# A change to a kernel

A Trainium2 kernel in raw Bass. Each change is traced through the code before it is run; then its result is given, and at the end why.

## The inputs

From the reference program:

~~~python
D_MODEL = 1024
BATCH = 1
SEQ = 4096
DEPTH = 2
N_A_LAYERS = DEPTH // 2
N_B_LAYERS = DEPTH - N_A_LAYERS
POOL_WINDOWS = (2, 4, 8, 16)
N_POOL_GROUPS = len(POOL_WINDOWS)
POOL_GROUP = D_MODEL // N_POOL_GROUPS
MAX_POOL = max(POOL_WINDOWS)
HEAD_DIM = 64
N_Q_HEADS = D_MODEL // HEAD_DIM
N_KV_HEADS = 4
Q_PER_KV = N_Q_HEADS // N_KV_HEADS
WINDOW = 128
BLOCK = 128
ROPE_THETA = 10000.0
N_GROUPS = 4
EXPERTS_PER_GROUP = 8
N_EXPERTS = N_GROUPS * EXPERTS_PER_GROUP
TOP_K_IN_GROUP = 2
D_EXPERT = 512
PLE_DIM = 256
EPS = 1e-6
kernel_name = 'yoco_pool_swa_sink_hier_moe_ple'
_drawn_inputs = setup_inputs
def setup_inputs(seed: int = 0) -> dict:
    key = jax.random.key(seed)
    ks = jax.random.split(key, 32)
    f32 = jnp.float32
    def nrm(k, shape, scale):
        return jax.random.normal(k, shape, f32) * scale
    D = D_MODEL
    QD = N_Q_HEADS * HEAD_DIM
    KD = N_KV_HEADS * HEAD_DIM
    positions = (jnp.arange(SEQ, dtype=jnp.int32)[None, :]
                 + jax.random.randint(ks[2], (BATCH, 1), 0, 1024, dtype=jnp.int32))
    return {
        'x': nrm(ks[0], (BATCH, SEQ, D), 1.0),
        'p': nrm(ks[1], (DEPTH, BATCH, SEQ, PLE_DIM), 1.0),
        'positions': positions,
        'g_mix': 1.0 + nrm(ks[3], (DEPTH, D), 0.05),
        'g_ffn': 1.0 + nrm(ks[4], (DEPTH, D), 0.05),
        'pool_w': nrm(ks[5], (N_A_LAYERS, N_POOL_GROUPS, POOL_GROUP, POOL_GROUP), POOL_GROUP ** -0.5),
        'pool_scale': 1.0 + nrm(ks[6], (N_A_LAYERS, D), 0.1),
        'g_kv': 1.0 + nrm(ks[7], (D,), 0.05),
        'w_k': nrm(ks[8], (D, KD), D ** -0.5),
        'w_v': nrm(ks[9], (D, KD), D ** -0.5),
        'w_q': nrm(ks[10], (N_B_LAYERS, D, QD), D ** -0.5),
        'w_o': nrm(ks[11], (N_B_LAYERS, QD, D), QD ** -0.5),
        'sinks': nrm(ks[12], (N_B_LAYERS, N_Q_HEADS), 0.5),
        'w_group_router': nrm(ks[13], (DEPTH, D, N_GROUPS), D ** -0.5),
        'b_group_router': nrm(ks[14], (DEPTH, N_GROUPS), 0.01),
        'w_expert_router': nrm(ks[15], (DEPTH, D, N_EXPERTS), D ** -0.5),
        'b_expert_router': nrm(ks[16], (DEPTH, N_EXPERTS), 0.01),
        'w_exp_gate': nrm(ks[17], (DEPTH, N_EXPERTS, D, D_EXPERT), D ** -0.5),
        'w_exp_up': nrm(ks[18], (DEPTH, N_EXPERTS, D, D_EXPERT), D ** -0.5),
        'w_exp_down': nrm(ks[19], (DEPTH, N_EXPERTS, D_EXPERT, D), D_EXPERT ** -0.5),
        'g_ple': 1.0 + nrm(ks[20], (DEPTH, D), 0.05),
        'w_ple_gate': nrm(ks[21], (DEPTH, D, D), D ** -0.5),
        'w_ple_up': nrm(ks[22], (DEPTH, PLE_DIM, D), 0.5 * PLE_DIM ** -0.5),
        'g_final': 1.0 + nrm(ks[23], (D,), 0.05),
    }
def setup_inputs(seed=0):
    import zlib
    import numpy as np
    out = dict(_drawn_inputs(seed))
    spreads = {}
    factors = {'g_kv': 4.008,
     'sinks': 24.594,
     'b_group_router': 3.15,
     'b_expert_router': 2.951,
     'g_ple': 5.188}
    for name, (base, spread) in spreads.items():
        noise = np.random.default_rng([zlib.crc32(name.encode()), seed]).standard_normal(out[name].shape)
        drawn = base * np.exp(spread * noise) if base else spread * noise
        out[name] = __import__('jax').numpy.asarray(drawn.astype(out[name].dtype))
    for name, factor in factors.items():
        out[name] = (out[name] * factor).astype(out[name].dtype)
    return out
~~~

## The kernel

This version passes the check below. Parts that the changes do not touch are left out, as marked.

~~~python
from contextlib import ExitStack
import numpy as np
import concourse.bass as bass
from concourse import mybir
F32 = mybir.dt.float32
BF16 = mybir.dt.bfloat16
I32 = mybir.dt.int32
U32 = mybir.dt.uint32
ALU = mybir.AluOpType
ACT = mybir.ActivationFunctionType
AX_X = mybir.AxisListType.X
P = 128
D = 1024
T = 4096
NT = T // P
KD = D // P
WINDOWS = (2, 4, 8, 16)
POOL_GROUP = D // len(WINDOWS)
TAIL = max(WINDOWS)
HEAD = 64
NQ = 16
NKV = 4
KVW = NKV * HEAD
NGRP = 4
EPG = 8
NE = NGRP * EPG
NLOG = NGRP + NE
F = 512
KF = F // P
PLE = 256
KPLE = PLE // P
EPS = 1e-6
NEG = -1.0e30
# ... lines 34 to 40 stand in the diff
        return
    eng.wait_ge(sem, value)
class Mem:
    def __init__(self, nc, tag, stack):
        self.nc, self.tag, self.stack = nc, tag, stack
        stack.enter_context(nc.cleanup_on_exit())
    def sb(self, name, shape, dt=F32):
        return self.stack.enter_context(self.nc.sbuf_tensor(f"{self.tag}_{name}", shape, dt))
    def ps(self, name, shape, dt=F32):
        return self.stack.enter_context(self.nc.psum_tensor(f"{self.tag}_ps_{name}", shape, dt))
    def sem(self, name):
        return self.nc.alloc_semaphore(f"{self.tag}_{name}")
    def sems(self, names):
        return [self.sem(n) for n in names.split()]
def row(vec):
    n = vec.shape[0]
    return vec.rearrange("(o n) -> o n", o=1).to_broadcast([P, n])
def mm3(pe, out, lhs_hi, lhs_lo, rhs_hi, rhs_lo, first, last):
    pe.matmul(out, lhs_hi, rhs_hi, start=first, stop=False)
    pe.matmul(out, lhs_hi, rhs_lo, start=False, stop=False)
    return pe.matmul(out, lhs_lo, rhs_hi, start=False, stop=last)
def constants_phase(nc, C):
    with ExitStack() as stack:
        m = Mem(nc, "cst", stack)
        keep = m.sb("keep", [P, 4, P])
        count = m.sb("count", [P, P])
        inv_count = m.sb("inv_count", [P, 4, P])
        filled, masked, band_ready = m.sems("filled masked band_ready")
        block = stack.enter_context(nc.Block())
        @block.gpsimd
        def _(pool):
            pool.memset(C.ident[:], 0.0).then_inc(filled, 1)
# ... lines 73 to 109 left out
        def _(dve):
            dve.wait_ge(masked, 17)
            dve.tensor_copy(C.ident_bf[:], C.ident[:]).then_inc(band_ready, 1)
# ... lines 113 to 117 left out
            dve.tensor_tensor(inv_count[:], inv_count[:], keep[:], ALU.mult).then_inc(band_ready, 1)
            dve.wait_ge(band_ready, 7)
            for g, w in enumerate(WINDOWS):
                dve.scalar_tensor_tensor(out=C.band[:, g, :], in0=keep[:, g, :], scalar=1.0 / w, in1=C.ident[:],
                                         op0=ALU.mult, op1=ALU.subtract).then_inc(band_ready, 1)
                dve.tensor_tensor(C.band_first[:, g, :], inv_count[:, g, :], C.ident[:],
                                  ALU.subtract).then_inc(band_ready, 1)
def load_router(nc, sp, A, m_wr, m_bias, layer, loaded):
    with nc.allow_non_contiguous_dma(reason="router columns, once"):
        sp.dma_start(m_wr[:, :, 0:NGRP],
                     A["w_group_router"][layer].rearrange("(k p) n -> p k n", p=P)).then_inc(loaded, 16)
        sp.dma_start(m_wr[:, :, NGRP:NLOG],
                     A["w_expert_router"][layer].rearrange("(k p) n -> p k n", p=P)).then_inc(loaded, 16)
        sp.dma_start(m_bias[:, 0:NGRP], row(A["b_group_router"][layer])).then_inc(loaded, 16)
        sp.dma_start(m_bias[:, NGRP:NLOG], row(A["b_expert_router"][layer])).then_inc(loaded, 16)
def pool_phase(nc, A, C):
    with ExitStack() as stack:
# ... lines 135 to 152 left out
        ps_pool = m.ps("pool", [P, KD, P])
        ps_mix = m.ps("mix", [P, D])
        ps_T = m.ps("T", [P, KD, P])
        ps_log = m.ps("log", [P, 512])
        loaded, folded, w_ready = m.sems("loaded folded w_ready")
        x_loaded, h1_stored, row_stored = ([m.sem(f"{n}{u}") for u in (0, 1)] for n in ("x_ld", "h1_st", "row_st"))
        ssx_done, msx_done, rsx_done, xn_done, pool_done, pooled_done, mix_done, h1_done = m.sems(
            "ssx_done msx_done rsx_done xn_done pool_done pooled_done mix_done h1_done")
        ssh_done, msh_done, rsh_done, hn_done, hi_done, lo_done, T_done, hnT_done, log_done, logits_done = m.sems(
            "ssh_done msh_done rsh_done hn_done hi_done lo_done T_done hnT_done log_done logits_done")
# ... lines 163 to 167 left out
        zeros_done, spare_filled = m.sems("zeros_done spare_filled")
        block = stack.enter_context(nc.Block())
        def steps(eng, step):
            step(0, 0, True, False)
            step(1, 1, True, True)
            with eng.Fori(1, NT // 2) as i:
# ... lines 174 to 177 left out
        def _(sp):
# ... lines 179 to 185 left out
            def step(t, u, mixer, router, more=True):
# ... lines 187 to 190 left out
                if router:
                    sp.wait_ge(lo_done, t)
                    sp.dma_start(row_t[t - 1], hrow[v][:]).then_inc(row_stored[v], 16)
                if mixer:
                    sp.wait_ge(h1_done, t + 1)
                    sp.dma_start(h1_t[t], h1[u][:]).then_inc(h1_stored[u], 16)
                    sp.dma_start(spare_t[t + (MAX_TILES + 1 - NT)], zeros[:]).then_inc(spare_filled, 16)
# ... lines 198 to 200 left out
            with sp.Fori(1, NT // 2 - 1) as i:
# ... lines 202 to 223 left out
        def _(act):
            def step(t, u, mixer, router):
# ... lines 226 to 229 left out
                if mixer:
# ... lines 231 to 235 left out
                    act.activation(xn[u][:], x[u][:], ACT.Copy, scale=rsx[:, u:u + 1]).then_inc(xn_done, 1)
                if router:
                    act.wait_ge(hn_done, t)
                    wait(act, row_stored[v], done(t - 3, v) if not isinstance(t, int) or t >= 3 else 0)
                    act.activation(hrow[v][:, 0:D], hn[v][:], ACT.Copy).then_inc(hi_done, 1)
                if mixer:
                    act.wait_ge(pool_done, t + 1)
                    wait(act, mix_done, t)
                    act.activation(pooled[:], ps_pool[:], ACT.Copy).then_inc(pooled_done, 1)
            steps(act, step)
        @block.vector
        def _(dve):
            dve.wait_ge(loaded, 16 * 8)
            for k in range(KD):
                g = k * P // POOL_GROUP
                dve.scalar_tensor_tensor(out=wpool[:, k, :], in0=wpool[:, k, :], scalar=g_mix[:, k:k + 1],
                                         in1=scale_row[:, g * POOL_GROUP:(g + 1) * POOL_GROUP],
                                         op0=ALU.mult, op1=ALU.mult).then_inc(w_ready, 1)
            def step(t, u, mixer, router):
                v = 1 - u
                if router:
                    dve.wait_ge(ssh_done, t)
                    dve.tensor_scalar(msh[:, v:v + 1], ssh[:, v:v + 1], 1.0 / D, EPS, ALU.mult, ALU.add).then_inc(msh_done, 1)
                if mixer:
                    dve.wait_ge(ssx_done, t + 1)
                    dve.tensor_scalar(msx[:, u:u + 1], ssx[:, u:u + 1], 1.0 / D, EPS, ALU.mult, ALU.add).then_inc(msx_done, 1)
                if router:
                    dve.wait_ge(rsh_done, t)
                    wait(dve, T_done, t - 2)
                    dve.scalar_tensor_tensor(out=hn[v][:], in0=h1[v][:], scalar=rsh[:, v:v + 1], in1=g_ffn[:],
                                             op0=ALU.mult, op1=ALU.mult).then_inc(hn_done, 1)
                    dve.wait_ge(hi_done, t)
                    dve.wait_ge(hn_done, t)
                    dve.tensor_tensor(hrow[v][:, D:2 * D], hn[v][:], hrow[v][:, 0:D], ALU.subtract).then_inc(lo_done, 1)
# ... lines 270 to 272 left out
                if mixer:
                    dve.wait_ge(mix_done, t + 1)
                    wait(dve, h1_stored[u], done(t - 2, u) if not isinstance(t, int) or t >= 2 else 0)
                    dve.tensor_tensor(h1[u][:], ps_mix[:], x[u][:], ALU.add).then_inc(h1_done, 1)
                if router:
                    dve.wait_ge(log_done, t)
                    dve.tensor_tensor(C.logits[:, bass.ds(t - 1, 1), :].rearrange("p a b -> p (a b)"), ps_log[:, 0:NLOG], bias[:],
# ... lines 280 to 282 left out
        def _(pe):
            pe.wait_ge(w_ready, KD)
            def step(t, u, mixer, router):
                v = 1 - u
                if mixer:
                    pe.wait_ge(xn_done, t + 1)
                    wait(pe, pooled_done, t)
                    first = isinstance(t, int) and t == 0
# ... lines 291 to 320 left out
def route_phase(nc, C, layer):
    with ExitStack() as stack:
        m = Mem(nc, f"rt{layer}", stack)
# ... lines 324 to 330 left out
        el = m.sb("el", [P, NT, NE])
# ... lines 332 to 336 left out
        one_hot = [m.sb(f"one_hot{c}", [P, NT, NE]) for c in (0, 1)]
        both = m.sb("both", [P, NT, NE])
        total = m.sb("total", [P, NT, NE])
        scan = [m.sb(f"scan{c}", [P, NT, NE]) for c in (0, 1)]
        tiles_i = m.sb("tiles_i", [P, NE], I32)
        tiles_f = [m.sb(f"tiles_f{c}", [P, NE]) for c in (0, 1, 2)]
        ends_f = m.sb("ends_f", [P, NE + 1])
# ... lines 344 to 351 left out
        is_hi = [m.sb(f"is_hi{c}", [P, B, MAX_TILES], BF16) for c in (0, 1)]
        token = [m.sb(f"token{c}", [P, B, 2, MAX_TILES], BF16) for c in (0, 1)]
        part = m.sb("part", [P, 2, MAX_TILES])
        ps_before = m.ps("before", [P, NT, NE])
        ps_total = m.ps("total", [P, NT, NE])
        ps_token = m.ps("token", [P, 512])
        s, e_in, e_out, ranked, summed, hot_done, token_done = m.sems(
            "dve_step exp_in exp_out ranked summed hot_done token_done")
# ... lines 360 to 367 left out
        def _(pe):
            pe.wait_ge(ranked, 1)
            for h in (0, 1):
                tt = slice(h * NT // 2, (h + 1) * NT // 2)
# ... lines 372 to 374 left out
            for b in range(2 * NT // B):
                pe.wait_ge(hot_done, b + 1)
                for j in range(B):
                    mm = pe.matmul(ps_token[:, 0:2 * MAX_TILES], is_lo[b % 2][:, j, :],
                                   token[b % 2][:, j, :, :].rearrange("p a b -> p (a b)"),
                                   start=b == 0 and j == 0, stop=b == 2 * NT // B - 1 and j == B - 1)
                mm.then_inc(token_done, 1)
        @block.vector
        def _(dve):
# ... lines 384 to 397 left out
            dve.tensor_tensor(ex[:], gl[:, :, 0:NGRP], gmax[:, :, 0:1].to_broadcast([P, NT, NGRP]),
                              ALU.subtract).then_inc(e_in, 1)
# ... lines 400 to 402 left out
            link(dve.tensor_scalar(pen[:], pen[:], -NEG, NEG, ALU.mult, ALU.add))
# ... lines 404 to 412 left out
            dve.tensor_tensor(ediff[:], emax[:, :, 1], emax[:, :, 0], ALU.subtract).then_inc(e_in, 1)
            for c in (0, 1):
                link(dve.tensor_copy(esel[:, c, :], eidx[:, :, c]))
                link(dve.tensor_tensor(one_hot[c][:], C.iota[:, 0:NE].unsqueeze(1).to_broadcast([P, NT, NE]),
                                       esel[:, c, :].unsqueeze(2).to_broadcast([P, NT, NE]), ALU.is_equal))
# ... lines 418 to 422 left out
            link(dve.tensor_tensor(den[:], den[:], esum[:], ALU.mult))
            link(dve.reciprocal(C.gates[:, 0, :], den[:]))
            link(dve.tensor_tensor(C.gates[:, 1, :], C.gates[:, 0, :], ediff[:], ALU.mult))
# ... lines 426 to 442 left out
            while step < NE:
                dve.tensor_copy(tiles_f[1 - b][:, 0:step], tiles_f[b][:, 0:step])
                link(dve.tensor_tensor(tiles_f[1 - b][:, step:NE], tiles_f[b][:, step:NE], tiles_f[b][:, 0:NE - step], ALU.add))
                b, step = 1 - b, 2 * step
            link(dve.memset(ends_f[:, 0:1], 0.0))
            link(dve.tensor_copy(ends_f[:, 1:NE + 1], tiles_f[b][:]))
            link(dve.tensor_copy(C.ends[:], ends_f[0:1, :]))
            link(dve.tensor_tensor(scan[a][:], scan[a][:], total[:], ALU.subtract))
            link(dve.tensor_tensor(scan[a][:], scan[a][:], ps_before[:], ALU.add))
            link(dve.scalar_tensor_tensor(out=scan[a][:], in0=ends_f[:, 0:NE].unsqueeze(1).to_broadcast([P, NT, NE]),
                                          scalar=float(P), in1=scan[a][:], op0=ALU.mult, op1=ALU.add))
            for c in (0, 1):
                link(dve.tensor_tensor(scan[1 - a][:], scan[a][:], one_hot[c][:], ALU.mult))
                link(dve.reduce_sum(slot_f[:, c, :], scan[1 - a][:], axis=AX_X))
            link(dve.tensor_copy(slot_i[:], slot_f[:]))
            link(dve.tensor_scalar(slot_f[:], slot_f[:], float(P), None, ALU.add))
            link(dve.tensor_copy(C.slot_row[:], slot_f[:]))
            flat = slot_i[:].rearrange("p c t -> p (c t)")
            link(dve.tensor_scalar(lo_i[:], flat, P - 1, None, ALU.bitwise_and))
            link(dve.tensor_scalar(hi_i[:], flat, 7, None, ALU.arith_shift_right))
            link(dve.tensor_copy(lo_f[:], lo_i[:]))
            link(dve.tensor_copy(hi_f[:], hi_i[:]))
            for b8 in range(2 * NT // B):
                w = b8 % 2
                cols = slice(b8 * B, (b8 + 1) * B)
                wait(dve, token_done, b8 - 1)
                t0 = b8 * B % NT
                dve.tensor_tensor(is_lo[w][:], C.iota[:].unsqueeze(1).to_broadcast([P, B, P]),
                                  lo_f[:, cols].unsqueeze(2).to_broadcast([P, B, P]), ALU.is_equal)
                link(dve.tensor_tensor(is_hi[w][:], C.iota[:, 0:MAX_TILES].unsqueeze(1).to_broadcast([P, B, MAX_TILES]),
                                       hi_f[:, cols].unsqueeze(2).to_broadcast([P, B, MAX_TILES]), ALU.is_equal))
                dve.tensor_scalar(token[w][:, :, 0, :], is_hi[w][:], C.lane[:, 0:1], None, ALU.mult)
                link(dve.tensor_tensor(token[w][:, :, 1, :], is_hi[w][:],
                                       C.iota[:, t0:t0 + B].unsqueeze(2).to_broadcast([P, B, MAX_TILES]), ALU.mult))
                dve.sem_inc(hot_done, 1)
            dve.wait_ge(token_done, 2 * NT // B)
            link(dve.tensor_copy(part[:].rearrange("p a b -> p (a b)"), ps_token[:, 0:2 * MAX_TILES]))
            link(dve.scalar_tensor_tensor(out=part[:, 0, :], in0=part[:, 1, :], scalar=float(P), in1=part[:, 0, :],
                                          op0=ALU.mult, op1=ALU.add))
            link(dve.tensor_copy(C.slot_token[:], part[:, 0, :]))
# ... lines 483 to 489 stand in the diff
        xrow = m.sb("xrow", [P, 2 * D], BF16)
        xT = m.sb("xT", [P, 2, KD, P], BF16)
        silu = m.sb("silu", [P, F])
        a32 = m.sb("a32", [P, F])
        a = m.sb("a", [P, 2, F], BF16)
# ... lines 495 to 509 stand in the diff
        block = stack.enter_context(nc.Block())
# ... lines 511 to 542 stand in the diff
                with act.Fori(first, end) as k:
                    act.wait_ge(gate_mm, k + 1)
                    act.activation(silu[:], ps_gate[:], ACT.Silu).then_inc(silu_done, 1)
                    store(k - 1, y_stored)
# ... lines 547 to 567 stand in the diff
                pool.sem_inc(token_seen, 1)
                pool.indirect_dma_start(xrow[:], None, C.hn_rows, bass.IndirectOffsetOnAxis(ap=token[:, 0:1], axis=0)).then_inc(gathered, 16)
            def tiles(e):
                first, end = bounds(pool, e)
                with pool.Fori(first, end) as k:
                    pool.wait_ge(xT_mm, k + 1)
                    gather(k + 1)
# ... lines 575 to 611 stand in the diff
                pe.wait_ge(gathered, 16 * k + 16)
                for h in (0, 1):
# ... lines 614 to 645 stand in the diff
def split_weights(nc, C, tag, gains, jobs):
    depth = 4
    with ExitStack() as stack:
        m = Mem(nc, tag, stack)
        width = max(job[2].shape[1] for job in jobs)
        raw = [m.sb(f"raw{i}", [P, width]) for i in range(depth)]
        raw_loaded = [m.sem(f"raw_loaded{i}") for i in range(depth)]
        gain_loaded, gain_done, hi_done, lo_done = m.sems("gain_loaded gain_done hi_done lo_done")
        block = stack.enter_context(nc.Block())
        @block.sync
        def _(sp):
            with nc.allow_non_contiguous_dma(reason="one gain per partition, once"):
                for vec, _, gain in gains:
                    sp.dma_start(gain, vec.rearrange("(k p) -> p k", p=P)).then_inc(gain_loaded, 16)
            for n, (sources, _, hi, _) in enumerate(jobs):
                wait(sp, lo_done, n - depth + 1)
                for parts, rows in sources:
                    sp.dma_start(raw[n % depth][parts, 0:hi.shape[1]], rows).then_inc(raw_loaded[n % depth], 16)
        loads = [0] * depth
        landed = []
        for n, (sources, _, _, _) in enumerate(jobs):
            loads[n % depth] += 16 * len(sources)
            landed.append(loads[n % depth])
        @block.scalar
        def _(act):
            wait(act, gain_done, len(gains))
            for n, (_, gain, hi, _) in enumerate(jobs):
                act.wait_ge(raw_loaded[n % depth], landed[n])
                act.activation(hi, raw[n % depth][:, 0:hi.shape[1]], ACT.Copy,
                               scale=1.0 if gain is None else gain).then_inc(hi_done, 1)
        @block.vector
        def _(dve):
            wait(dve, gain_loaded, 16 * len(gains))
            for _, factor, gain in gains:
                dve.tensor_scalar(gain, gain, factor, None, ALU.mult).then_inc(gain_done, 1)
            wait(dve, gain_done, len(gains))
            for n, (_, gain, hi, lo) in enumerate(jobs):
                dve.wait_ge(hi_done, n + 1)
                src = raw[n % depth][:, 0:hi.shape[1]]
                dve.scalar_tensor_tensor(out=lo, in0=src, scalar=1.0 if gain is None else gain, in1=hi,
                                         op0=ALU.mult, op1=ALU.subtract).then_inc(lo_done, 1)
def rotary_tables(nc, A, C, cos, sin):
# ... lines 688 to 696 left out
    with ExitStack() as stack:
# ... lines 698 to 702 left out
        loaded, step_done, ready = m.sems("loaded step_done ready")
# ... lines 704 to 714 left out
        def _(dve):
# ... lines 716 to 724 left out
            shape = [P, NT, nf]
            link(dve.tensor_tensor(sin[:], pos[:].unsqueeze(2).to_broadcast(shape), inv[:].unsqueeze(1).to_broadcast(shape), ALU.mult))
            link(dve.tensor_scalar(turns[:], sin[:], 1.0 / two_pi, magic, ALU.mult, ALU.add))
            link(dve.tensor_scalar(turns[:], turns[:], -magic, None, ALU.add))
            for c in (c1, c2, c3):
                link(dve.scalar_tensor_tensor(out=sin[:], in0=turns[:], scalar=-c, in1=sin[:], op0=ALU.mult, op1=ALU.add))
            link(dve.tensor_scalar(turns[:], sin[:], float(np.pi / 2), -two_pi, ALU.is_gt, ALU.mult))
# ... lines 732 to 734 left out
def done(t, u):
    return 16 * ((t - u) // 2 + 1) if isinstance(t, int) else t * 8 + (16 - 8 * u)
def combine_phase(nc, A, C, layer, out):
    qkv = layer == 0
    with ExitStack() as stack:
        m = Mem(nc, f"cb{layer}", stack)
# ... lines 741 to 743 left out
        gains = [(A["g_ple"][layer], 1.0, g_ple[:])]
        rows = lambda w, k: [(slice(0, P), w[k * P:(k + 1) * P, :])]
        jobs = [(rows(A["w_ple_gate"][layer], k), g_ple[:, k:k + 1], wg[:, 0, k, :], wg[:, 1, k, :]) for k in range(KD)]
        jobs += [(rows(A["w_ple_up"][layer], k), None, wu[:, 0, k, :], wu[:, 1, k, :]) for k in range(KPLE)]
# ... lines 748 to 760 left out
        split_weights(nc, C, f"cw{layer}", gains, jobs)
# ... lines 762 to 770 left out
        xT = [m.sb(f"xT{u}", [P, 2, KD, P], BF16) for u in (0, 1)]
# ... lines 772 to 786 left out
        ps_x = m.ps("x", [P, 2, KD, P], BF16)
        ps_p = m.ps("p", [P, 2, KPLE, P], BF16)
        ps = [m.ps(f"b{i}", [P, 512]) for i in range(5)]
        ps_gate, ps_up = (ps[0], ps[2]), (ps[1], ps[3])
        ps_q, ps_kv = (ps[4], ps[0]), ps[1]
        g_loaded = m.sem("g_loaded")
        h_ld, p_ld, y_ld, h3_st, o_st = ([m.sem(f"{n}{u}") for u in (0, 1)] for n in ("h_ld", "p_ld", "y_ld", "h3_st", "o_st"))
        slot_done, slot_seen, part_done, h2_done, ss2_done, ms2_done, rs2_done = m.sems("slot_done slot_seen part_done h2_done ss2_done ms2_done rs2_done")
        xh_done, xl_done, ph_done, pl_done, x_mm, xT_done, pT_done = m.sems("xh_done xl_done ph_done pl_done x_mm xT_done pT_done")
        gate_mm, up_mm, th_done, mid_done, h3_done = m.sems("gate_mm up_mm th_done mid_done h3_done")
        ss3_done, ms3_done, rs3_done, x3h_done, x3l_done, x3_mm, x3T_done = m.sems("ss3_done ms3_done rs3_done x3h_done x3l_done x3_mm x3T_done")
        q_mm, kv_mm, v_done, rot_mul, rot_add, o_done, q_st = m.sems("q_mm kv_mm v_done rot_mul rot_add o_done q_st")
        h_t = C.h_mid.rearrange("(t p) d -> t p d", p=P)
        p_t = A["p"][layer].rearrange("b (t p) d -> (b t) p d", p=P)
# ... lines 801 to 805 left out
        def steps(eng, step):
# ... lines 807 to 810 left out
            with eng.Fori(1, NT // 2 - 1) as i:
# ... lines 812 to 817 left out
        def _(sp):
            if not qkv:
                sp.dma_start(g_final[:], row(A["g_final"])).then_inc(g_loaded, 16)
            def step(s, u, load, head, mid_, tail):
                if load:
# ... lines 823 to 849 left out
        def _(pool):
            def step(s, u, load, head, mid_, tail):
                if load:
                    t = s + 2
                    wait(pool, h2_done, t - 1)
                    at = slice(t, t + 1) if isinstance(t, int) else bass.ds(t, 1)
# ... lines 856 to 858 left out
                    for c, y in enumerate((y0, y1)):
                        pool.indirect_dma_start(y[u][:], None, C.y_rows,
                                                bass.IndirectOffsetOnAxis(ap=slot[u][:, c:c + 1], axis=0)).then_inc(y_ld[u], 16)
# ... lines 862 to 871 left out
        def _(act):
            def step(s, u, load, head, mid_, tail):
# ... lines 874 to 880 left out
                if head:
# ... lines 882 to 884 left out
                    act.activation(ph[:, 0, :], p_in[v][:], ACT.Copy).then_inc(ph_done, 1)
# ... lines 886 to 889 left out
                if tail and qkv:
# ... lines 891 to 893 left out
                    act.activation(x3[:, 0, :], h3[v][:], ACT.Copy, scale=rs3[:, 0:1]).then_inc(x3h_done, 1)
                if head:
                    t = s + 1
                    act.wait_ge(rs2_done, t + 1)
                    act.activation(x[:, 0, :], h2[v][:], ACT.Copy, scale=rs2[:, 0:1]).then_inc(xh_done, 1)
                if mid_:
                    for h in (0, 1):
                        act.wait_ge(gate_mm, 2 * s + h + 1)
                        wait(act, mid_done, 2 * s + h - 1)
                        act.activation(th[:, h, :], ps_gate[h][:], ACT.Tanh, scale=0.5).then_inc(th_done, 1)
            steps(act, step)
        @block.vector
        def _(dve):
            if not qkv:
                dve.wait_ge(g_loaded, 16)
            def rotate(t, at, src, dst, heads, n, mm, mm_count, pairs):
                nf = HEAD // 2
                shape = [P, heads, nf]
# ... lines 912 to 916 left out
                dve.tensor_tensor(ra[:, 0:w].rearrange("p (h f) -> p h f", f=nf), src.rearrange("p (h f) -> p h f", f=nf),
                                  c.to_broadcast([P, 2 * heads, nf]), ALU.mult)
                s4 = src.rearrange("p (h two f) -> p h two f", two=2, f=nf)
                a4 = ra[:, 0:w].rearrange("p (h two f) -> p h two f", two=2, f=nf)
                b4 = rb[:, 0:w].rearrange("p (h two f) -> p h two f", two=2, f=nf)
                dve.tensor_tensor(b4[:, :, 0, :], s4[:, :, 1, :], sn.to_broadcast(shape), ALU.mult)
                dve.tensor_tensor(b4[:, :, 1, :], s4[:, :, 0, :], sn.to_broadcast(shape), ALU.mult).then_inc(rot_mul, 1)
                dve.wait_ge(rot_mul, 3 * t + n + 1)
                for half, op in ((0, ALU.subtract), (1, ALU.add)):
# ... lines 926 to 931 left out
                    last = dve.tensor_tensor(o, i0, i1, op)
                last.then_inc(rot_add, 1)
            def step(s, u, load, head, mid_, tail):
                v = 1 - u
                if tail:
                    t = s - 1
                    dve.wait_ge(ss3_done, t + 1)
                    dve.tensor_scalar(ms3[:], ss3[:], 1.0 / D, EPS, ALU.mult, ALU.add).then_inc(ms3_done, 1)
                if head:
# ... lines 941 to 944 left out
                    dve.scalar_tensor_tensor(out=h2[v][:], in0=y0[v][:], scalar=C.gates[:, 0, at], in1=hin[v][:],
                                             op0=ALU.mult, op1=ALU.add).then_inc(part_done, 1)
                    dve.wait_ge(part_done, t + 1)
                    dve.scalar_tensor_tensor(out=h2[v][:], in0=y1[v][:], scalar=C.gates[:, 1, at], in1=h2[v][:],
                                             op0=ALU.mult, op1=ALU.add).then_inc(h2_done, 1)
                    dve.wait_ge(ph_done, t + 1)
                    dve.tensor_tensor(ph[:, 1, :], p_in[v][:], ph[:, 0, :], ALU.subtract).then_inc(pl_done, 1)
                    dve.wait_ge(ss2_done, t + 1)
                    dve.tensor_scalar(ms2[:], ss2[:], 1.0 / D, EPS, ALU.mult, ALU.add).then_inc(ms2_done, 1)
                if tail and qkv:
                    t = s - 1
                    dve.wait_ge(x3h_done, t + 1)
                    dve.scalar_tensor_tensor(out=x3[:, 1, :], in0=h3[v][:], scalar=rs3[:, 0:1], in1=x3[:, 0, :],
                                             op0=ALU.mult, op1=ALU.subtract).then_inc(x3l_done, 1)
# ... lines 959 to 961 left out
                if tail and not qkv:
                    t = s - 1
                    dve.wait_ge(rs3_done, t + 1)
                    wait(dve, o_st[v], done(t - 2, v) if not isinstance(t, int) or t >= 2 else 0)
                    dve.scalar_tensor_tensor(out=o_out[v][:], in0=h3[v][:], scalar=rs3[:, 0:1], in1=g_final[:],
                                             op0=ALU.mult, op1=ALU.mult).then_inc(o_done, 1)
                if head:
                    t = s + 1
                    dve.wait_ge(xh_done, t + 1)
                    dve.scalar_tensor_tensor(out=x[:, 1, :], in0=h2[v][:], scalar=rs2[:, 0:1], in1=x[:, 0, :],
                                             op0=ALU.mult, op1=ALU.subtract).then_inc(xl_done, 1)
                def residual(h):
                    c = slice(512 * h, 512 * h + 512)
                    dve.wait_ge(th_done, 2 * s + h + 1)
                    dve.wait_ge(up_mm, 2 * s + h + 1)
                    wait(dve, h3_done, 2 * s + h - 1)
                    dve.scalar_tensor_tensor(out=mid[:, h, :], in0=th[:, h, :], scalar=1.0, in1=ps_up[h][:],
                                             op0=ALU.add, op1=ALU.mult).then_inc(mid_done, 1)
                    dve.wait_ge(mid_done, 2 * s + h + 1)
                    dve.scalar_tensor_tensor(out=h3[u][:, c], in0=mid[:, h, :], scalar=0.5, in1=h2[u][:, c],
                                             op0=ALU.mult, op1=ALU.add).then_inc(h3_done, 1)
                if mid_:
                    if qkv:
                        wait(dve, h3_st[u], done(s - 2, u) if not isinstance(s, int) or s >= 2 else 0)
                    residual(0)
                if head:
# ... lines 988 to 990 left out
                    dve.tensor_copy(xT[v][:], ps_x[:]).then_inc(xT_done, 1)
# ... lines 992 to 1003 left out
        def _(pe):
# ... lines 1005 to 1008 left out
            def step(s, u, load, head, mid_, tail):
                v = 1 - u
                if tail and qkv:
                    t = s - 1
                    pe.wait_ge(x3l_done, t + 1)
                    if mid_:
                        pe.wait_ge(xT_done, s + 1)
# ... lines 1016 to 1019 left out
                def gate_up(h):
# ... lines 1021 to 1024 left out
                    product(ps_gate[h][:], xT[u], wg, KD, c).then_inc(gate_mm, 1)
# ... lines 1026 to 1029 left out
                    product(ps_up[h][:], pT[u], wu, KPLE, c).then_inc(up_mm, 1)
                if mid_:
                    pe.wait_ge(xT_done, s + 1)
                    pe.wait_ge(pT_done, s + 1)
                    gate_up(0)
                if head:
# ... lines 1036 to 1038 left out
                    wait(pe, xT_done, t)
# ... lines 1040 to 1051 left out
                if tail and qkv:
# ... lines 1053 to 1055 left out
                    product(ps_q[0][:], x3T, wq, KD, slice(0, 512)).then_inc(q_mm, 1)
                    if mid_:
                        pe.wait_ge(th_done, 2 * s + 1)
                    product(ps_q[1][:], x3T, wq, KD, slice(512, 1024)).then_inc(q_mm, 1)
                    if mid_:
                        pe.wait_ge(mid_done, 2 * s + 1)
                    product(ps_kv[:], x3T, wkv, KD, slice(0, 512)).then_inc(kv_mm, 1)
            steps(pe, step)
def attention_phase(nc, A, C):
    NP = NQ // 2
    with ExitStack() as stack:
        m = Mem(nc, "att", stack)
        wo = m.sb("wo", [P, 2, KD, D], BF16)
        src = A["w_o"][0].rearrange("(jj s i e) n -> jj i s e n", jj=2, s=2, i=4)
# ... lines 1070 to 1100 left out
        loaded, fixed = m.sems("loaded fixed")
        q_ld, kv_ld, h3_ld, h4_st, row_st = ([m.sem(f"{n}{u}") for u in (0, 1)] for n in ("q_ld", "kv_ld", "h3_ld", "h4_st", "row_st"))
        turn_mm, qT_done, kT_done, v_done, mask_done = m.sems("turn_mm qT_done kT_done v_done mask_done")
        s_mm, top_open, mx_done, nmx_done, e_done, pT_mm, pT_done, pv_mm = m.sems("s_mm top_open mx_done nmx_done e_done pT_mm pT_done pv_mm")
        diff_done, esink_done, den_done, rden_done, o_done, oh_done, ol_done, oT_mm, oT_done = m.sems(
            "diff_done esink_done den_done rden_done o_done oh_done ol_done oT_mm oT_done")
        wo_mm, h4_done, ss_done, ms_done, rs_done, hn_done, hi_done, lo_done, hnT_mm, hnT_done, log_mm, log_done = m.sems(
# ... lines 1108 to 1125 left out
        def _(sp):
# ... lines 1127 to 1133 left out
            def step(s, u, load, attend, tail):
# ... lines 1135 to 1150 left out
                if tail:
                    t = s - 1
                    sp.wait_ge(lo_done, t + 1)
# ... lines 1154 to 1170 left out
        def _(act):
            def step(s, u, load, attend, tail):
                v = 1 - u
                if attend:
                    act.wait_ge(turn_mm, s + 1)
                    wait(act, s_mm, NP * s)
                    act.activation(qT[:], ps_s[:].rearrange("p a b c -> p (a b c)"), ACT.Copy).then_inc(qT_done, 1)
# ... lines 1178 to 1190 left out
                def tail_hi():
                    t = s - 1
                    act.wait_ge(hn_done, t + 1)
                    wait(act, row_st[v], done(t - 2, v) if not isinstance(t, int) or t >= 2 else 0)
                    act.activation(hrow[v][:, 0:D], hn[:], ACT.Copy).then_inc(hi_done, 1)
# ... lines 1196 to 1205 left out
                if tail:
# ... lines 1207 to 1209 left out
                    act.activation(hnT[:], ps_x[:], ACT.Copy).then_inc(hnT_done, 1)
                if attend:
# ... lines 1212 to 1215 left out
                    act.activation(o[:, 0, :], o32[:], ACT.Copy).then_inc(oh_done, 1)
            steps(act, step)
        @block.vector
        def _(dve):
            dve.wait_ge(loaded, 16 * 9)
            def step(s, u, load, attend, tail):
# ... lines 1222 to 1242 left out
                def top(c):
# ... lines 1244 to 1255 left out
                    dve.tensor_scalar(nmx[:, 2 * c:2 * c + 2], mx[:, 2 * c:2 * c + 2], -1.0, None, ALU.mult).then_inc(nmx_done, 1)
                def turned(c):
# ... lines 1258 to 1260 left out
                def tail_part(n):
                    t = s - 1
                    if n == 0:
                        dve.wait_ge(wo_mm, t + 1)
                        dve.wait_ge(h3_ld[v], done(t, v))
                        wait(dve, h4_st[v], done(t - 2, v) if not isinstance(t, int) or t >= 2 else 0)
                        dve.tensor_tensor(h4[v][:], ps_x[:], h3[v][:], ALU.add).then_inc(h4_done, 1)
                    if n == 1:
                        dve.wait_ge(ss_done, t + 1)
                        dve.tensor_scalar(ms[:], ss[:], 1.0 / D, EPS, ALU.mult, ALU.add).then_inc(ms_done, 1)
                    if n == 2:
                        dve.wait_ge(rs_done, t + 1)
                        wait(dve, hnT_mm, t)
                        dve.scalar_tensor_tensor(out=hn[:], in0=h4[v][:], scalar=rs[:, 0:1], in1=g_ffn[:],
                                                 op0=ALU.mult, op1=ALU.mult).then_inc(hn_done, 1)
                    if n == 3:
                        dve.wait_ge(hi_done, t + 1)
                        dve.wait_ge(hn_done, t + 1)
                        dve.tensor_tensor(hrow[v][:, D:2 * D], hn[:], hrow[v][:, 0:D], ALU.subtract).then_inc(lo_done, 1)
# ... lines 1280 to 1298 left out
                if attend:
# ... lines 1300 to 1306 left out
                    dve.tensor_tensor(o32[:].rearrange("p (n e) -> p n e", e=HEAD), ps_o[:],
                                      den[:].unsqueeze(2).to_broadcast([P, NQ, HEAD]), ALU.mult).then_inc(o_done, 1)
                    dve.wait_ge(oh_done, s + 1)
                    dve.wait_ge(o_done, s + 1)
                    dve.tensor_tensor(o[:, 1, :], o32[:], o[:, 0, :], ALU.subtract).then_inc(ol_done, 1)
# ... lines 1312 to 1403 left out
        self.ident_bf = m.sb("ident_bf", [P, P], BF16)
        self.before = m.sb("before", [P, P])
# ... lines 1406 to 1419 left out
        self.ends = m.sb("ends", [1, NE + 1], I32)
# ... lines 1421 to 1429 left out
        C = Shared(nc, stack)
# ... lines 1431 to 1440 left out
def kernel(**inputs):
# ... lines 1442 to 1445 left out
    for name in _INS:
        arrays[f"in_{name}"] = a = np.ascontiguousarray(inputs[name])
        A[name] = nc.dram_tensor(f"in_{name}", a.shape, mybir.dt.from_np(a.dtype), kind="ExternalInput").ap()
# ... lines 1449 to 1452 left out
~~~

## The check

Each version is built for the chip and then run in the instruction-level simulator with its race detector on. The run must end, and the outputs must be finite and agree with the reference within bounds. A version can fail by a data race, a semaphore race, a deadlock, NaN or inf, wrong values, a read of memory that it has not written, or a refusal by the build. The simulator fills memory that was never written with NaN and refuses most reads of bytes that still belong to an earlier tile.

## Change 1, to the kernel above

~~~diff
--- before.py
+++ after.py
@@ -34,7 +34,7 @@
 MAX_TILES = 2 * NT + NE
 WCHUNK = 2048
 NCHUNK = 3 * D * F // P // WCHUNK
-RAW = 3
+POOL_CHUNKS = 4
 INV_FREQ = (np.float32(10000.0) ** (-np.arange(0, HEAD, 2, dtype=np.float32) / np.float32(HEAD))).astype(np.float32)
 def wait(eng, sem, value):
     if isinstance(value, int) and value <= 0:
@@ -483,7 +483,7 @@
 def experts_phase(nc, A, C, layer):
     with ExitStack() as stack:
         m = Mem(nc, f"ex{layer}", stack)
-        raw = m.sb("raw", [P, RAW, WCHUNK])
+        raw = m.sb("raw", [P, NCHUNK, WCHUNK])
         w_hi = [m.sb(f"w_hi{u}", [P, NCHUNK * WCHUNK], BF16) for u in (0, 1)]
         w_lo = [m.sb(f"w_lo{u}", [P, NCHUNK * WCHUNK], BF16) for u in (0, 1)]
         token = m.sb("token", [P, 1], I32)
@@ -495,15 +495,17 @@
         aT = m.sb("aT", [P, 2, KF, P], BF16)
         y = m.sb("y", [P, D])
         ps_gate = m.ps("gate", [P, F])
-        ps_up = m.ps("up", [P, F])
+        ps_up = [m.ps(f"up{h}", [P, 512]) for h in (0, 1)]
         ps_xT = m.ps("xT", [P, 2, KD, P], BF16)
-        ps_aT = m.ps("aT", [P, 2, KF, P], BF16)
+        turned = "p (h k n) -> p h k n"
+        ps_aT = [m.ps("aT", [P, 2, KF // 2, P], BF16)[:],
+                 ps_up[0][:, F // 2:512].bitcast(BF16).rearrange(turned, h=2, k=KF // 2)]
         ps_y = m.ps("y", [P, D])
-        raw_loaded = [m.sem(f"raw_loaded{i}") for i in range(RAW)]
-        hi_done, lo_done, token_done, gathered, xT_mm, xT_done = m.sems("hi_done lo_done token_done gathered xT_mm xT_done")
-        gate_mm, silu_done, up_mm, a32_done, a_hi_done, a_done = m.sems("gate_mm silu_done up_mm a32_done a_hi_done a_done")
+        raw_loaded = [m.sem(f"raw_loaded{c}") for c in range(NCHUNK)]
+        hi_done, pool_lo, dve_lo, token_done, token_seen, gathered, xT_mm, xT_done = m.sems(
+            "hi_done pool_lo dve_lo token_done token_seen gathered xT_mm xT_done")
+        gate_mm, silu_done, up_mm, a_mul, a_done = m.sems("gate_mm silu_done up_mm a_mul a_done")
         aT_mm, aT_done, down_mm, y_done, y_stored, last_stored = m.sems("aT_mm aT_done down_mm y_done y_stored last_stored")
-        token_seen = m.sem("token_seen")
         halves = "l e (h k p) n -> (l e h) p k n"
         src = [A[n].rearrange(halves, p=P, k=WCHUNK // w) for n, w in (("w_exp_gate", F), ("w_exp_up", F), ("w_exp_down", D))]
         y_t = C.y_rows.rearrange("(t p) d -> t p d", p=P)
@@ -511,32 +513,37 @@
         def bounds(eng, e):
             return (eng.value_load(C.ends[0:1, bass.ds(e, 1)], min_val=0, max_val=MAX_TILES - 2),
                     eng.value_load(C.ends[0:1, bass.ds(e + 1, 1)], min_val=1, max_val=MAX_TILES - 1))
+        def wait_split(eng, e, c):
+            if c < POOL_CHUNKS:
+                eng.wait_ge(pool_lo, POOL_CHUNKS * e + c + 1)
+            else:
+                eng.wait_ge(dve_lo, (NCHUNK - POOL_CHUNKS) * e + c - POOL_CHUNKS + 1)
+        def lo_part(eng, e, u, c, lo_done):
+            eng.wait_ge(hi_done, NCHUNK * e + c + 1)
+            w = slice(c * WCHUNK, (c + 1) * WCHUNK)
+            eng.tensor_tensor(w_lo[u][:, w], raw[:, c, :], w_hi[u][:, w], ALU.subtract).then_inc(lo_done, 1)
         @block.sync
         def _(sp):
             def load(e, c):
                 part, half = divmod(c, 2)
-                s = src[part]
-                ap = s[layer * 2 * NE + 2 * e + half]
-                sp.dma_start(raw[:, c % RAW, :].rearrange("p (k n) -> p k n", k=ap.shape[1]), ap).then_inc(raw_loaded[c % RAW], 16)
-            for c in range(RAW):
+                ap = src[part][layer * 2 * NE + 2 * e + half]
+                sp.dma_start(raw[:, c, :].rearrange("p (k n) -> p k n", k=ap.shape[1]), ap).then_inc(raw_loaded[c], 16)
+            for c in range(NCHUNK):
                 load(0, c)
             with sp.Fori(0, NE - 1) as e:
-                for c in range(RAW, RAW + NCHUNK):
-                    sp.wait_ge(lo_done, NCHUNK * e + c - RAW + 1)
-                    load(e + c // NCHUNK, c % NCHUNK)
-            for c in range(RAW, NCHUNK):
-                sp.wait_ge(lo_done, NCHUNK * (NE - 1) + c - RAW + 1)
-                load(NE - 1, c)
+                for c in range(NCHUNK):
+                    wait_split(sp, e, c)
+                    load(e + 1, c)
         @block.scalar
         def _(act):
             def split(e, u, ends):
                 for c in range(NCHUNK):
-                    act.wait_ge(raw_loaded[c % RAW], 16 * (NCHUNK // RAW * e + c // RAW + 1))
+                    act.wait_ge(raw_loaded[c], 16 * (e + 1))
                     if ends is not None:
-                        act.wait_ge((gate_mm, up_mm, down_mm)[c // 2], ends)
-                    act.activation(w_hi[u][:, c * WCHUNK:(c + 1) * WCHUNK], raw[:, c % RAW, :], ACT.Copy).then_inc(hi_done, 1)
+                        act.wait_ge((gate_mm, up_mm, down_mm)[c // 2], ends * (1, 2, 2)[c // 2])
+                    act.activation(w_hi[u][:, c * WCHUNK:(c + 1) * WCHUNK], raw[:, c, :], ACT.Copy).then_inc(hi_done, 1)
             def store(k, stored):
-                act.wait_ge(y_done, k + 2)
+                act.wait_ge(y_done, 2 * k + 4)
                 act.dma_start(y_t[k + 1], y[:]).then_inc(stored, 16)
             def tiles(e):
                 first, end = bounds(act, e)
@@ -547,21 +554,18 @@
                 return end
             split(0, 0, None)
             split(1, 1, None)
+            end = tiles(0)
             with act.Fori(0, NE // 2 - 1) as i:
                 for u in (0, 1):
-                    end = tiles(2 * i + u)
                     split(2 * i + u + 2, u, end)
-            for e in (NE - 2, NE - 1):
-                end = tiles(e)
+                    end = tiles(2 * i + u + 1)
             store(end - 1, last_stored)
             act.wait_ge(last_stored, 16)
         @block.gpsimd
         def _(pool):
             def split(e, u):
-                for c in range(NCHUNK):
-                    pool.wait_ge(hi_done, NCHUNK * e + c + 1)
-                    w = slice(c * WCHUNK, (c + 1) * WCHUNK)
-                    pool.tensor_tensor(w_lo[u][:, w], raw[:, c % RAW, :], w_hi[u][:, w], ALU.subtract).then_inc(lo_done, 1)
+                for c in range(POOL_CHUNKS):
+                    lo_part(pool, e, u, c, pool_lo)
             def gather(k):
                 pool.tensor_copy(token[:], C.slot_token[:, bass.ds(k, 1)]).then_inc(token_done, 1)
                 pool.wait_ge(token_done, k + 1)
@@ -575,37 +579,51 @@
             gather(0)
             split(0, 0)
             split(1, 1)
+            tiles(0)
             with pool.Fori(0, NE // 2 - 1) as i:
                 for u in (0, 1):
-                    tiles(2 * i + u)
                     split(2 * i + u + 2, u)
-            for e in (NE - 2, NE - 1):
-                tiles(e)
+                    tiles(2 * i + u + 1)
+            tiles(NE - 1)
         @block.vector
         def _(dve):
+            def split(e, u):
+                for c in range(POOL_CHUNKS, NCHUNK):
+                    lo_part(dve, e, u, c, dve_lo)
             def take_x(k):
                 dve.wait_ge(xT_mm, k + 1)
                 dve.tensor_copy(xT[:], ps_xT[:]).then_inc(xT_done, 1)
-            dve.memset(y[:], 0.0).then_inc(y_done, 1)
-            take_x(0)
             def tiles(e):
                 first, end = bounds(dve, e)
                 with dve.Fori(first, end) as k:
                     dve.wait_ge(silu_done, k + 1)
-                    dve.wait_ge(up_mm, k + 1)
-                    dve.tensor_tensor(a[:, 0, :], silu[:], ps_up[:], ALU.mult).then_inc(a_hi_done, 1)
-                    dve.tensor_tensor(a32[:], silu[:], ps_up[:], ALU.mult).then_inc(a32_done, 1)
-                    dve.wait_ge(a_hi_done, k + 1)
-                    dve.wait_ge(a32_done, k + 1)
-                    dve.tensor_tensor(a[:, 1, :], a32[:], a[:, 0, :], ALU.subtract).then_inc(a_done, 1)
-                    dve.wait_ge(aT_mm, k + 1)
-                    dve.tensor_copy(aT[:], ps_aT[:]).then_inc(aT_done, 1)
+                    for h in (0, 1):
+                        c = slice(h * F // 2, (h + 1) * F // 2)
+                        dve.wait_ge(up_mm, 2 * k + h + 1)
+                        dve.tensor_tensor(a[:, 0, c], silu[:, c], ps_up[h][:, 0:F // 2], ALU.mult)
+                        dve.tensor_tensor(a32[:, c], silu[:, c], ps_up[h][:, 0:F // 2], ALU.mult).then_inc(a_mul, 1)
+                        dve.wait_ge(a_mul, 2 * k + h + 1)
+                        dve.tensor_tensor(a[:, 1, c], a32[:, c], a[:, 0, c], ALU.subtract).then_inc(a_done, 1)
+                    for h in (0, 1):
+                        j = slice(h * KF // 2, (h + 1) * KF // 2)
+                        dve.wait_ge(aT_mm, 2 * k + h + 1)
+                        dve.tensor_copy(aT[:, :, j, :], ps_aT[h]).then_inc(aT_done, 1)
                     take_x(k + 1)
-                    dve.wait_ge(down_mm, k + 1)
                     dve.wait_ge(y_stored, 16 * k + 16)
-                    dve.tensor_copy(y[:], ps_y[:]).then_inc(y_done, 1)
-            with dve.Fori(0, NE) as e:
-                tiles(e)
+                    for n in (0, 1):
+                        dve.wait_ge(down_mm, 2 * k + n + 1)
+                        c = slice(512 * n, 512 * n + 512)
+                        dve.tensor_copy(y[:, c], ps_y[:, c]).then_inc(y_done, 1)
+            dve.memset(y[:], 0.0).then_inc(y_done, 2)
+            take_x(0)
+            split(0, 0)
+            split(1, 1)
+            tiles(0)
+            with dve.Fori(0, NE // 2 - 1) as i:
+                for u in (0, 1):
+                    split(2 * i + u + 2, u)
+                    tiles(2 * i + u + 1)
+            tiles(NE - 1)
         @block.tensor
         def _(pe):
             def turn_x(k):
@@ -614,32 +632,42 @@
                     for j in range(KD):
                         mm = pe.transpose(ps_xT[:, h, j, :], xrow[:, h * D + j * P:h * D + (j + 1) * P], C.ident_bf[:])
                 mm.then_inc(xT_mm, 1)
+            def turn_a(k, h):
+                pe.wait_ge(a_done, 2 * k + h + 1)
+                for part in (0, 1):
+                    for i in range(KF // 2):
+                        j = h * KF // 2 + i
+                        mm = pe.transpose(ps_aT[h][:, part, i, :], a[:, part, j * P:(j + 1) * P], C.ident_bf[:])
+                mm.then_inc(aT_mm, 1)
+            def into_f(ps, u, part, c):
+                for j in range(KD):
+                    w = slice((part * KD + j) * F + c.start, (part * KD + j) * F + c.stop)
+                    mm = mm3(pe, ps, xT[:, 0, j, :], xT[:, 1, j, :], w_hi[u][:, w], w_lo[u][:, w], j == 0, j == KD - 1)
+                return mm
             turn_x(0)
             def tiles(e, u):
                 first, end = bounds(pe, e)
                 with pe.Fori(first, end) as k:
                     pe.wait_ge(xT_done, k + 1)
-                    for part, ps, mm_done in ((0, ps_gate, gate_mm), (1, ps_up, up_mm)):
-                        pe.wait_ge(lo_done, NCHUNK * e + 2 * part + 2)
-                        for j in range(KD):
-                            w = slice((part * KD + j) * F, (part * KD + j + 1) * F)
-                            mm = mm3(pe, ps[:], xT[:, 0, j, :], xT[:, 1, j, :], w_hi[u][:, w], w_lo[u][:, w], j == 0, j == KD - 1)
-                        mm.then_inc(mm_done, 1)
+                    wait_split(pe, e, 1)
+                    into_f(ps_gate[:], u, 0, slice(0, F)).then_inc(gate_mm, 1)
+                    wait_split(pe, e, 3)
+                    for h in (0, 1):
+                        into_f(ps_up[h][:, 0:F // 2], u, 1, slice(h * F // 2, (h + 1) * F // 2)).then_inc(up_mm, 1)
+                    turn_a(k, 0)
                     turn_x(k + 1)
-                    pe.wait_ge(a_done, k + 1)
+                    turn_a(k, 1)
+                    wait_split(pe, e, NCHUNK - 1)
+                    pe.wait_ge(y_done, 2 * k + 2)
                     for h in (0, 1):
-                        for j in range(KF):
-                            mm = pe.transpose(ps_aT[:, h, j, :], a[:, h, j * P:(j + 1) * P], C.ident_bf[:])
-                    mm.then_inc(aT_mm, 1)
-                    pe.wait_ge(lo_done, NCHUNK * e + NCHUNK)
-                    pe.wait_ge(aT_done, k + 1)
-                    pe.wait_ge(y_done, k + 1)
-                    for n in (0, 1):
-                        for j in range(KF):
-                            w = slice(2 * KD * F + j * D + n * 512, 2 * KD * F + j * D + (n + 1) * 512)
-                            mm = mm3(pe, ps_y[:, n * 512:(n + 1) * 512], aT[:, 0, j, :], aT[:, 1, j, :], w_hi[u][:, w],
-                                     w_lo[u][:, w], j == 0, j == KF - 1)
-                    mm.then_inc(down_mm, 1)
+                        pe.wait_ge(aT_done, 2 * k + h + 1)
+                        for n in (0, 1):
+                            for j in range(h * KF // 2, (h + 1) * KF // 2):
+                                w = slice(2 * KD * F + j * D + n * 512, 2 * KD * F + j * D + (n + 1) * 512)
+                                mm = mm3(pe, ps_y[:, n * 512:(n + 1) * 512], aT[:, 0, j, :], aT[:, 1, j, :], w_hi[u][:, w],
+                                         w_lo[u][:, w], j == 0, j == KF - 1)
+                            if h == 1:
+                                mm.then_inc(down_mm, 1)
             with pe.Fori(0, NE // 2) as i:
                 for u in (0, 1):
                     tiles(2 * i + u, u)
~~~

### Trace

**Step 1. Hunks in order.**
- Constants: `RAW = 3` goes and `POOL_CHUNKS = 4` comes. NCHUNK = 3·1024·512/128/2048 = 6.
- `raw` becomes [P, 6, 2048] fp32.
- PSUM: `ps_up` becomes two tensors. `ps_aT[0]` is [P,2,2,128] bf16, and `ps_aT[1]` is the upper half of `ps_up[0]`, bitcast.
- Semaphores: `raw_loaded` per chunk, `pool_lo`/`dve_lo` for `lo_done`, and `a_mul` for `a_hi_done`/`a32_done`.
- `wait_split` and `lo_part` are new, and the SP load loop is rewritten.
- ACT: scaled `ends` waits, `store` on `2 * k + 4`, loop rotated.
- Pool: four chunks, loop rotated. DVE: two chunks, half-width `a`, half-width `aT`, split `y` copy.
- PE: half groups, `turn_a`, down product reordered, `down_mm` twice per tile.

**Step 2. Space.** `raw` grows from 24 to 48 KiB. With `w_hi` and `w_lo` at 48 KiB each and about 20 KiB of smaller tensors, this phase prints near 164 KiB of about 208. The `Shared` tensors are mostly left out, so the exact total cannot be formed. PSUM banks: gate 1, up 2, xT 2, aT 1, y 2, which is eight if the 1 KiB aT occupies a bank. The combine phase has the same need: a 1 KiB `ps_p`, a two-bank `ps_x` and five one-bank tensors must come to eight.

**Step 3. Does the shared bank collide?** The transposes into `ps_aT[1]` lie in the bank of `ps_up[0]`. `turn_a(k, 1)` waits `a_done >= 2k+2`. DVE gives that increment after both halves have read `ps_up`, and its queue is FIFO. The reverse hazard is the next up group writing this bank while DVE copies `ps_aT[1]`. PE passes `aT_done >= 2k+2` before the second half of the down product, hence before tile k+1. A bf16 transpose clears the bank's written bits, as the Trainium skill's PSUM page states, but the up group is closed by then. The transposes write contiguous even runs, which that page accepts. Safe.

**Step 4. Down groups.** For h=0, n=0 and n=1 open groups in two different banks with `j == 0`; h=1 continues with j=2,3. No flag crosses banks. `down_mm` reaches 2k+1 after n=0 and 2k+2 after n=1, matching `2 * k + n + 1`. DVE copies bank 0 of `ps_y` while PE writes bank 1, which is a different bank. The next tile waits `y_done` at 2k+4, reached after both copies. The memset gives 2, so k=0 passes `2 * k + 2`.

**Step 5. Split counts.** Chunk 1 of expert e needs `pool_lo` 4e+2, chunk 3 needs 4e+4, chunk 5 needs `dve_lo` 2e+2. Pool gives four per expert and DVE two. SP reloads `raw[c]` for e+1 after the lo part of e, which itself followed `hi_done`. `raw_loaded[c]` is then 16(e+1)+16 for the next expert, as ACT expects. Consistent.

**Step 6. First tile, k=0.** ACT stores y into `y_t[0]` after `y_done >= 2`, and DVE passes `y_stored >= 16`. PE runs gate, up, `turn_a(0,0)`, `turn_x(1)`, `turn_a(0,1)`. Of PE's work, Pool's `gather(1)` waits only for `xT_mm >= 1`. `take_x(1)` follows `xT_mm >= 2`, issued behind the up products that read xT. No cycle here.

**Step 7. Is `w_hi` still protected in the rotated ACT loop?** The lines are `end = tiles(0)`, then inside `act.Fori(0, NE // 2 - 1)`, for u: `split(2 * i + u + 2, u, end)` followed by `end = tiles(2 * i + u + 1)`. The Fori body is traced once. When u=0 is traced, `end` is the value loaded by `tiles(0)` before the loop. The later Python assignment does not feed back into the emitted wait.
- i=0, u=0: `split(2, 0, ends[1])`. Buffer 0 belongs to expert 0, so this bound is right.
- i=0, u=1: the bound comes from `tiles(1)`, also right.
- i=1, u=0: `split(4, 0, ...)` overwrites expert 2's weights and should wait for `ends[3]`, but the emitted wait still holds `ends[1]`. It is already met.

**Step 8. Does something else order that write?** ACT has just run `tiles(2)`. For its last tile k it waited `gate_mm >= k+1`, so chunks 0 and 1 are covered. `store(k - 1, y_stored)` waits `y_done >= 2k+2`, which tells only of tile k-1. The `up_mm` wait is 2·ends[1] and the `down_mm` wait the same, both passed long ago. `raw_loaded` for expert 4 rests on the lo parts of expert 3, which Pool and DVE did before `tiles(2)`. So nothing orders the ACT write of `w_hi[0]` chunks 2 to 5 after PE's reads of them for expert 2's last tile. Chunk 2 can be written while the up matmuls run. The down chunks 4 and 5 are more exposed, because PE reaches them only after the `a` round trip through DVE. `lo_part` follows `hi_done` alone, so `w_lo[0]` inherits the fault. The order is missing whenever expert 2 has a tile. With 8192 choices over 32 experts it almost surely has one.

**Step 9. Does ACT visit every expert?** The loop has i from 0 to 14, so `tiles(2 * i + u + 1)` runs 1 through 30. The old `for e in (NE - 2, NE - 1)` is removed, and Pool and DVE add `tiles(NE - 1)`, but ACT goes straight to `store(end - 1, last_stored)`. Expert 31 gets no silu. DVE would wait `silu_done >= k+1` at its first tile for ever, as long as expert 31 has a tile. This is a second fault, a hang, and it lies some 29 experts later than the first.

**Step 10. Weighing.** Both faults are in the ACT rotation. The stale bound takes effect at expert 4's split in the first experts phase, with the weights already prefetched and PE still in expert 2's last tile. The missing `tiles(31)` stops the same phase only at its end. With the race detector on, the unordered write of `w_hi[0]` against PE's reads should be met first. The hang would be what shows if the detector let that pass. The forecast is a data race.

Verdict before the run: it fails with a data race (chance of passing: 2 in 100).

### Result

The version failed with a data race.

~~~text
RaceCondition: Single-core race (core 0)
WRITE(ex0_w_hi0) without proper synchronization with prior op READ(ex0_w_hi0) which is PE instruction #2103, but this WRITE is only synchronized with PE instructions through #2100.
Prior Instruction I-2079 :  PE Matmult out=[dt.float32@ex0_ps_up0_set:[[512, 128], [1, 256]]] in=[dt.bfloat16@ex0_w_hi0_set+4096:[[12288, 128], [1, 256]], dt.bfloat16@ex0_xT_set+1024:[[2048, 128], [1, 128]]] start_tensor_calc=False stop_tensor_calc=False tile_size=(128, 128) tile_position=(0, 0) 
Current Instruction I-1287 : ACT Activation wait:S[ex0_up_mm]>=R[Activation_tmp_1284] out=[dt.bfloat16@ex0_w_hi0_set+4096:[[12288, 128], [1, 2048]]] in=[dt.float32@ex0_raw_set+4096:[[12288, 128], [1, 2048]], 0, 1, 0] func=ActivationFunctionType.Copy  update:S[ex0_hi_done]++1
~~~

## Trying a fix

Steps 7 and 8 found it: ACT's write of ex0_w_hi0+4096 is chunk 2. That write is ordered through PE #2100, short of up matmul #2103. Each split needs its own expert's end, loaded in the body; restoring that order also returns the tiles(31) missed in step 9.

~~~diff
--- before.py
+++ after.py
@@ -555,9 +555,10 @@
             split(0, 0, None)
             split(1, 1, None)
-            end = tiles(0)
             with act.Fori(0, NE // 2 - 1) as i:
                 for u in (0, 1):
+                    end = tiles(2 * i + u)
                     split(2 * i + u + 2, u, end)
-                    end = tiles(2 * i + u + 1)
+            for e in (NE - 2, NE - 1):
+                end = tiles(e)
             store(end - 1, last_stored)
             act.wait_ge(last_stored, 16)
~~~

In every pass the wait before a split now uses the end of the expert whose buffer is overwritten, scaled by 1, 2 and 2 for the three counters. ACT visits experts 0 to 31 in the order that Pool and DVE use, and the last store waits for 2*end + 2, which is what y_done reaches. No space or count is added. The remaining risk is a hidden fault in the shared PSUM bank or the half-width counts, which recount cleanly. Chance of passing: 90 in 100.

The patched version passed the check.

The pass confirms that the new ACT order satisfies the check; it does not prove either half of the hunk alone, and the patched version was not run on a chip. It cures the fault and gives up only ACT's rotated loop, whose sequence of splits and tiles was the same as far as `tiles(30)`. "its own expert's end" is wrong: `split(4, 0, end)` needs the end of expert 2, the buffer's previous owner. The printed rotations of Pool and DVE carry no such register.

## Why change 1 failed

The deciding rule is in the Trainium skill's architecture overview: engines synchronise only through semaphores, and unsynchronised access to one memory is a real hazard. Before the change `end = tiles(2 * i + u)` stood directly before its split in the same body, so each trip's wait covered the old expert's reads. A chip would be harmed: PE could multiply expert 2's tile by expert 4's weights.

The trace in hindsight. Step 7 decided it: the register for u=0 is fixed before the loop. Step 8 gave the missing order, and the result confirms it for chunk 2.

One part of step 8 is false: "`w_lo[0]` inherits the fault" as a whole. DVE writes chunks 4 and 5 after its own `down_mm` wait for the last tile, and chunks 0 and 1 follow `gate_mm` through `hi_done`. Only Pool's chunks 2 and 3 are exposed.

Step 9's second fault stands in the code of the failing version, where ACT runs experts 0 to 30; the hang itself was not run. The patched version removes it with `for e in (NE - 2, NE - 1)`. Step 2 left the full total open, since the `Shared` tensors are mostly left out; the version did reach the simulator.

To carry over. When a loop is rotated so that a register loaded in one trip bounds a wait in the next, check which load the once-emitted wait holds on the second trip, and that every engine's peeled last call is still there.
